# Ordering around the token-index copy and the indirect gather in the GpSimd expert fetch

A Trainium2 kernel in raw Bass, reviewed for correctness before it was run.

## The reference

~~~python
import math
import jax, jax.numpy as jnp
from jax import lax
import numpy as np
D_MODEL = 1024
BATCH = 1
SEQ = 256
DEPTH = 2
GRID_W = 64
CTX_LEN = 256
N_HEADS = D_MODEL // 128
HEAD_DIM = 64
V_DIM = 2 * HEAD_DIM
QK_WIDTH = N_HEADS * 2 * HEAD_DIM
V_WIDTH = N_HEADS * V_DIM
F_GROUPS = 4
F_WIDTH = D_MODEL // 2
F_GROUP_DIM = F_WIDTH // F_GROUPS
IN_WIDTH = 2 * QK_WIDTH + V_WIDTH + F_WIDTH
Q_BLOCK = 128
ROPE_THETA = 10000.0
ROPE_AXIS_DIM = HEAD_DIM // 2
ROPE_HALF = ROPE_AXIS_DIM // 2
ATTN_SCALE = HEAD_DIM ** -0.5
N_EXPERTS = 16
N_GROUPS = 4
EXPERTS_PER_GROUP = N_EXPERTS // N_GROUPS
TOP_K = 2
D_EXPERT = D_MODEL // 2
EPS = 1e-6
kernel_name = "hybrid_diffattn_fourier_groupmoe_dit"
def rmsnorm(x, g):
    xf = x.astype(jnp.float32)
    y = xf * lax.rsqrt(jnp.mean(xf * xf, axis=-1, keepdims=True) + EPS)
    return (y * g.astype(jnp.float32)).astype(x.dtype)
def ada_chunks(cond, w, b):
    m = jax.nn.silu(cond) @ w + b
    return jnp.split(m, 6, axis=-1)
def modulate(h, shift, scale):
    return h * (1 + scale) + shift
def axial_rope_tables(n_tokens):
    rows = n_tokens // GRID_W
    row = jnp.broadcast_to(jnp.arange(rows)[:, None], (rows, GRID_W)).reshape(-1)
    col = jnp.broadcast_to(jnp.arange(GRID_W)[None, :], (rows, GRID_W)).reshape(-1)
    inv = ROPE_THETA ** (-jnp.arange(ROPE_HALF, dtype=jnp.float32) / ROPE_HALF)
    ang = jnp.concatenate([row[:, None] * inv, col[:, None] * inv], axis=-1)
    return jnp.cos(ang), jnp.sin(ang)
def apply_axial_rope(x, cos, sin):
    S = x.shape[1]
    xs = x.astype(jnp.float32).reshape(*x.shape[:-1], 2, 2, ROPE_HALF)
    x1, x2 = xs[..., 0, :], xs[..., 1, :]
    c = cos.reshape(S, 2, ROPE_HALF)[None, :, None, None]
    s = sin.reshape(S, 2, ROPE_HALF)[None, :, None, None]
    out = jnp.stack([x1 * c - x2 * s, x1 * s + x2 * c], axis=-2)
    return out.reshape(x.shape).astype(x.dtype)
def diff_attend(q, k, v, lam):
    s = jnp.einsum('bqhmd,bkhmd->bhmqk', q, k, preferred_element_type=jnp.float32) * ATTN_SCALE
    p = jax.nn.softmax(s, axis=-1)
    a = p[:, :, 0] - lam * p[:, :, 1]
    o = jnp.einsum('bhqk,bkhe->bqhe', a.astype(v.dtype), v, preferred_element_type=jnp.float32)
    return o.astype(v.dtype)
def fourier_mix(f):
    B, L, _ = f.shape
    fg = f.astype(jnp.float32).reshape(B, L, F_GROUPS, F_GROUP_DIM)
    z = jnp.fft.fftn(fg, axes=(1, 3), norm="ortho").real
    return z.reshape(B, L, F_WIDTH).astype(f.dtype)
def split_proj(u):
    lead = u.shape[:-1]
    q = u[..., :QK_WIDTH].reshape(*lead, N_HEADS, 2, HEAD_DIM)
    k = u[..., QK_WIDTH:2 * QK_WIDTH].reshape(*lead, N_HEADS, 2, HEAD_DIM)
    v = u[..., 2 * QK_WIDTH:2 * QK_WIDTH + V_WIDTH].reshape(*lead, N_HEADS, V_DIM)
    f = u[..., 2 * QK_WIDTH + V_WIDTH:]
    return q, k, v, f
def merge_branches(h, o, f, lam_init, g_subln, w_attn_out, w_four_out, w_gate, b_gate, w_out):
    o = rmsnorm(o, g_subln) * (1.0 - lam_init)
    y_attn = o.reshape(*o.shape[:-2], V_WIDTH) @ w_attn_out
    y_four = fourier_mix(f) @ w_four_out
    gates = jax.nn.sigmoid((h @ w_gate + b_gate).astype(jnp.float32)).astype(h.dtype)
    g_attn, g_four = gates[..., :D_MODEL], gates[..., D_MODEL:]
    return (g_attn * y_attn + g_four * y_four) @ w_out
def token_mixer(h_lat, h_ctx, w_in, lam, lam_init, g_subln, w_attn_out, w_four_out,
                w_gate, b_gate, w_out, cos, sin, with_ctx_out):
    B, S, _ = h_lat.shape
    q_l, k_l, v_l, f_l = split_proj(h_lat @ w_in)
    q_l = apply_axial_rope(q_l, cos, sin)
    k_l = apply_axial_rope(k_l, cos, sin)
    if with_ctx_out:
        q_c, k_c, v_c, f_c = split_proj(h_ctx @ w_in)
    else:
        u_kv = h_ctx @ w_in[:, QK_WIDTH:2 * QK_WIDTH + V_WIDTH]
        k_c = u_kv[..., :QK_WIDTH].reshape(*u_kv.shape[:-1], N_HEADS, 2, HEAD_DIM)
        v_c = u_kv[..., QK_WIDTH:].reshape(*u_kv.shape[:-1], N_HEADS, V_DIM)
    k_all = jnp.concatenate([k_c, k_l], axis=1)
    v_all = jnp.concatenate([v_c, v_l], axis=1)
    n_blk = S // Q_BLOCK
    qb = q_l.reshape(B, n_blk, Q_BLOCK, N_HEADS, 2, HEAD_DIM).swapaxes(0, 1)
    o_l = lax.map(lambda qq: diff_attend(qq, k_all, v_all, lam), qb)
    o_l = o_l.swapaxes(0, 1).reshape(B, S, N_HEADS, V_DIM)
    out_l = merge_branches(h_lat, o_l, f_l, lam_init, g_subln, w_attn_out, w_four_out,
                           w_gate, b_gate, w_out)
    if with_ctx_out:
        o_c = diff_attend(q_c, k_c, v_c, lam)
        out_c = merge_branches(h_ctx, o_c, f_c, lam_init, g_subln, w_attn_out, w_four_out,
                               w_gate, b_gate, w_out)
        return out_l, out_c
    return out_l, None
def moe(h, w_router, b_router, w_e_gate, w_e_up, w_e_down):
    aff = jax.nn.sigmoid(jnp.matmul(h, w_router, preferred_element_type=jnp.float32))
    sel = aff + b_router.astype(jnp.float32)
    group_score = lax.top_k(sel.reshape(-1, N_GROUPS, EXPERTS_PER_GROUP), TOP_K)[0].sum(-1)
    g_idx = jnp.argmax(group_score, axis=-1)
    in_group = (jnp.arange(N_EXPERTS) // EXPERTS_PER_GROUP)[None, :] == g_idx[:, None]
    _, top_idx = lax.top_k(jnp.where(in_group, sel, -jnp.inf), TOP_K)
    w_top = jnp.take_along_axis(aff, top_idx, axis=-1)
    w_top = w_top / jnp.sum(w_top, axis=-1, keepdims=True)
    gates = jnp.einsum('nk,nke->ne', w_top,
                       jax.nn.one_hot(top_idx, N_EXPERTS, dtype=jnp.float32)).astype(h.dtype)
    y = jnp.zeros_like(h)
    for e in range(N_EXPERTS):
        he = jax.nn.silu(h @ w_e_gate[e]) * (h @ w_e_up[e])
        y = y + gates[:, e:e + 1] * (he @ w_e_down[e])
    return y
def setup_inputs(seed: int = 0) -> dict:
    key = jax.random.key(seed)
    ks = jax.random.split(key, 24)
    f32 = jnp.float32
    L, D = DEPTH, D_MODEL
    nrm = lambda k, shape, s: jax.random.normal(k, shape, f32) * s
    return {
        "x": nrm(ks[0], (BATCH, SEQ, D), 1.0),
        "c": nrm(ks[1], (BATCH, D), 1.0),
        "ctx": nrm(ks[2], (BATCH, CTX_LEN, D), 1.0),
        "c_ctx": nrm(ks[3], (D,), 1.0),
        "w_ada": nrm(ks[4], (L, D, 6 * D), 0.5 * D ** -0.5),
        "b_ada": nrm(ks[5], (L, 6 * D), 0.02),
        "g_norm1": 1.0 + nrm(ks[6], (L, D), 0.02),
        "w_in": nrm(ks[7], (L, D, IN_WIDTH), D ** -0.5),
        "lam_qk": nrm(ks[8], (L, 4, HEAD_DIM), 0.1),
        "g_subln": 1.0 + nrm(ks[9], (L, V_DIM), 0.02),
        "w_attn_out": nrm(ks[10], (L, V_WIDTH, D), V_WIDTH ** -0.5),
        "w_four_out": nrm(ks[11], (L, F_WIDTH, D), F_WIDTH ** -0.5),
        "w_gate": nrm(ks[12], (L, D, 2 * D), D ** -0.5),
        "b_gate": nrm(ks[13], (L, 2 * D), 0.02),
        "w_out": nrm(ks[14], (L, D, D), D ** -0.5),
        "g_norm2": 1.0 + nrm(ks[15], (L, D), 0.02),
        "w_router": nrm(ks[16], (D, N_EXPERTS), D ** -0.5),
        "b_router": nrm(ks[17], (N_EXPERTS,), 0.01),
        "w_e_gate": nrm(ks[18], (L, N_EXPERTS, D, D_EXPERT), D ** -0.5),
        "w_e_up": nrm(ks[19], (L, N_EXPERTS, D, D_EXPERT), D ** -0.5),
        "w_e_down": nrm(ks[20], (L, N_EXPERTS, D_EXPERT, D), D_EXPERT ** -0.5),
        "g_final": 1.0 + nrm(ks[21], (D,), 0.02),
    }
def reference(x, c, ctx, c_ctx, w_ada, b_ada, g_norm1, w_in, lam_qk, g_subln, w_attn_out,
              w_four_out, w_gate, b_gate, w_out, g_norm2, w_router, b_router,
              w_e_gate, w_e_up, w_e_down, g_final):
    B, S, D = x.shape
    cos, sin = axial_rope_tables(S)
    for i in range(DEPTH):
        last = i == DEPTH - 1
        lam_init = 0.8 - 0.6 * math.exp(-0.3 * i)
        lp = lam_qk[i].astype(jnp.float32)
        lam = jnp.exp(jnp.sum(lp[0] * lp[1])) - jnp.exp(jnp.sum(lp[2] * lp[3])) + lam_init
        sh1, sc1, ga1, sh2, sc2, ga2 = [m[:, None, :] for m in ada_chunks(c, w_ada[i], b_ada[i])]
        csh1, csc1, cga1, csh2, csc2, cga2 = ada_chunks(c_ctx, w_ada[i], b_ada[i])
        h_l = modulate(rmsnorm(x, g_norm1[i]), sh1, sc1)
        h_c = modulate(rmsnorm(ctx, g_norm1[i]), csh1, csc1)
        out_l, out_c = token_mixer(h_l, h_c, w_in[i], lam, lam_init, g_subln[i], w_attn_out[i],
                                   w_four_out[i], w_gate[i], b_gate[i], w_out[i], cos, sin,
                                   not last)
        x = x + ga1 * out_l
        h2_l = modulate(rmsnorm(x, g_norm2[i]), sh2, sc2)
        if last:
            y = moe(h2_l.reshape(-1, D), w_router, b_router, w_e_gate[i], w_e_up[i], w_e_down[i])
            x = x + ga2 * y.reshape(B, S, D)
        else:
            ctx = ctx + cga1 * out_c
            h2_c = modulate(rmsnorm(ctx, g_norm2[i]), csh2, csc2)
            toks = jnp.concatenate([h2_c, h2_l], axis=1)
            y = moe(toks.reshape(-1, D), w_router, b_router, w_e_gate[i], w_e_up[i],
                    w_e_down[i]).reshape(B, CTX_LEN + S, D)
            ctx = ctx + cga2 * y[:, :CTX_LEN]
            x = x + ga2 * y[:, CTX_LEN:]
    return rmsnorm(x, g_final)
_drawn_inputs = setup_inputs
def setup_inputs(seed=0):
    import zlib
    import numpy as np
    out = dict(_drawn_inputs(seed))
    spreads = {}
    factors = {'g_norm1': 4.028, 'lam_qk': 3.019, 'g_subln': 3.098, 'b_gate': 4.179, 'g_final': 2.75}
    for name, (base, spread) in spreads.items():
        noise = np.random.default_rng([zlib.crc32(name.encode()), seed]).standard_normal(out[name].shape)
        drawn = base * np.exp(spread * noise) if base else spread * noise
        out[name] = __import__('jax').numpy.asarray(drawn.astype(out[name].dtype))
    for name, factor in factors.items():
        out[name] = (out[name] * factor).astype(out[name].dtype)
    return out
~~~

## The kernel before

This version passed the check below.

Parts that the change does not touch are left out, as marked.

~~~python
import math
from contextlib import ExitStack
import numpy as np
import concourse.bass as bass
from concourse import mybir
F32 = mybir.dt.float32
F32R = mybir.dt.float32r
I32 = mybir.dt.int32
U32 = mybir.dt.uint32
ACT = mybir.ActivationFunctionType
ALU = mybir.AluOpType
AX = mybir.AxisListType
P = 128
D = 1024
KT = D // P
T = 512
SEQ = 256
DEPTH = 2
HEADS = 8
HD = 64
FW = D // 2
FG = FW // P
NE = 16
DE = D // 2
KE = DE // P
EPS = 1e-6
ATT_SCALE = HD ** -0.5
BIG = 3.0e38
CK = 2
CW = 512
RAW = 8
SPL = 4
AG = 6 * D // CW
AR = 4 * AG
CPAD = 2 * AR - 4
BANKS = 7
EXP_CHUNKS = 12
V_BADA, V_G1, V_G2, V_BG, V_SUB, V_GF, V_C = 0, 48, 56, 64, 80, 81, 89
V_ROWS = 105
C_ID, C_ONE, C_TRI = 0, 128, 256
C_RC, C_RS = 384, 640
C_CD = 896
C_CL, C_SL = 1152, 1664
C_KG, C_KE = 2176, 2180
C_IOTA, C_TOK = 2196, 2324
C_COLS = 2332
# ... lines 47 to 75 left out
            + [("V", 0), ("V", 1), ("GA", 0), ("GA", 1), ("WA", 0), ("WA", 1), ("WO", 0), ("WO", 1)])
def stream_of(layer):
    ada = [(("ADA", 0, g), ch) for g in range(4, 12) for ch in range(4)]
    ada += [(("ADA", 1, g), ch) for g in range(12) for ch in range(4)]
    out = []
    for n, s in enumerate(steps_of(layer)):
        for ch in range(4):
            out.append((s, ch))
            if layer == 0:
                take = 1 if n % 3 == 0 else 2
                out += ada[:take]
                ada = ada[take:]
    assert layer or not ada
    return out
def build(nc, x, c, ctx_tok, c_ctx, w_ada, b_ada, g_norm1, w_in, lam_qk, g_subln, w_attn_out,
          w_four_out, w_gate, b_gate, w_out, g_norm2, w_router, b_router, w_e_gate, w_e_up,
          w_e_down, g_final, consts, out):
    es = ExitStack()
    base = -(-nc.sbuf_base // 64) * 64
    at = [base]
    def place(nbytes):
        o = at[0]
        at[0] += -(-nbytes // 32) * 32
        assert at[0] <= nc.sbuf_usable_end, (at[0], nc.sbuf_usable_end)
        return o
    def view(name, shape, dt, offset):
        return nc.alloc_sbuf_tensor_at(name, shape, dt, offset=offset)
    KB = 1024
    o_raw, o_hi, o_lo = place(RAW * 4 * KB), place(SPL * 4 * KB), place(SPL * 4 * KB)
    raw = view("w_raw", [P, RAW, CK, CW], F32, o_raw)
    whi4 = view("w_hi", [P, SPL, CK, CW], F32R, o_hi)
    wlo4 = view("w_lo", [P, SPL, CK, CW], F32R, o_lo)
    cst = view("cst", [P, C_COLS], F32, place(C_COLS * 4))
    rX, rH, rQ, rV, rG = place(16 * KB), place(32 * KB), place(32 * KB), place(16 * KB), place(32 * KB)
    X = view("x_feat", [P, KT, T], F32, rX)
    E = view("att_e", [P, 2, 2, T], F32, rX)
    A = view("att_a", [P, 2, T], F32, rX + 8 * KB)
    AT = view("att_at", [P, 2, T], F32, rX + 12 * KB)
    Hhi = view("h_hi", [P, KT, T], F32R, rH)
    Hlo = view("h_lo", [P, KT, T], F32R, rH + 16 * KB)
    O = view("o_tok", [P, 4, HEADS, P], F32, rH)
    whi8 = view("w_hi_more", [P, SPL, CK, CW], F32R, rH)
    wlo8 = view("w_lo_more", [P, SPL, CK, CW], F32R, rH + 16 * KB)
    h2T = view("h2_feat", [P, KT, T], F32, rH)
    h2tok = view("h2_tok", [P, 4, D], F32, rH + 16 * KB)
    QK = view("qk", [P, 2 * HEADS, T], F32, rQ)
    Zhi = view("z_hi", [P, FG, T], F32R, rQ)
    Zlo = view("z_lo", [P, FG, T], F32R, rQ + 8 * KB)
    OThi = view("ot_hi", [P, KT, T], F32R, rQ)
    OTlo = view("ot_lo", [P, KT, T], F32R, rQ + 16 * KB)
    sq = view("sq", [P, 2, T], F32, rQ)
    std = view("std", [P, T], F32, rQ + 4 * KB)
    rinv = view("rinv", [P, T], F32, rQ + 6 * KB)
    xn = view("xn", [P, 2, T], F32, rQ + 8 * KB)
    hf = view("hf", [P, 2, T], F32, rQ + 12 * KB)
    xg = view("xg", [P, 2, D], F32, rQ)
    xhi = view("xg_hi", [P, KT, P], F32R, rQ + 8 * KB)
    xlo = view("xg_lo", [P, KT, P], F32R, rQ + 12 * KB)
    ytile = view("ytile", [P, 2, D], F32, rQ + 16 * KB)
    zrow = view("zrow", [P, D], F32, rQ + 28 * KB)
    pick = view("pick", [P, 4, NE, P], F32R, rG)
    outt = view("outt", [P, 2, D], F32, rG)
    V = view("v_tok", [P, 4, D], F32, rV)
    FT = view("f_feat", [P, FG, T], F32, rV)
    osq = view("o_sq", [P, 4, HEADS, P], F32, rV)
    ot32 = view("ot32", [P, 2, T], F32, rV)
    sg = view("sg", [P, DE], F32, rV)
    gu = view("gu", [P, DE], F32, rV + 2 * KB)
    he = view("he", [P, DE], F32, rV + 4 * KB)
    hehi = view("he_hi", [P, KE, P], F32R, rV + 6 * KB)
    helo = view("he_lo", [P, KE, P], F32R, rV + 8 * KB)
    hT32 = view("he32", [P, KE, P], F32, rV + 10 * KB)
    G = view("g_four", [P, KT, T], F32, rG)
    GA = view("g_attn", [P, KT, T], F32, rG + 16 * KB)
    Y = view("dft_y", [P, 2, FG, 2, 2 * P], F32, rG + 16 * KB)
    rt = view("rope_t", [P, 2, SEQ], F32, rG + 16 * KB)
    tok0 = view("tok0", [P, 4, D], F32, rG)
    y1 = view("y1", [P, 4, D], F32, rG)
    y2 = view("y2", [P, 4, D], F32, rG + 16 * KB)
    ada_row = [view("ada_row_h", [P, CW], F32, rH + 30 * KB), view("ada_row_v", [P, CW], F32, rV + 8 * KB)]
    ada_row.append(ada_row[0])
    xT32 = view("xT32", [P, KT, P], F32, rG)
    def small(name, shape, dt=F32):
        return view(name, shape, dt, place(int(np.prod(shape[1:])) * 4))
    vrow = view("vrow", [P, P], F32, rV)
    vrow1 = view("vrow1", [P, P], F32, rV + KB)
    vec = [small(f"vec{i}", [P, V_ROWS]) for i in range(DEPTH)]
    mod = [small(f"mod{i}", [P, 48, 2]) for i in range(DEPTH)]
    sc1 = [small(f"sc1_{i}", [P, KT, 2]) for i in range(DEPTH)]
    sc2 = [small(f"sc2_{i}", [P, KT, 2]) for i in range(DEPTH)]
    csig = small("csig", [P, 16])
    csil = small("csil", [P, 16])
    cond = small("cond", [P, KT, CPAD], F32R)
    wr = small("wr", [P, KT, NE])
    brb = small("brb", [P, NE])
    epst = small("epst", [P, 1])
    warmed = small("warmed", [P, 1])
    lamv = view("lamv", [P, 4 * DEPTH, HD], F32, rV + 2 * KB)
    lprod = view("lprod", [P, 2 * DEPTH, HD], F32, rV + 4 * KB)
    lsum = small("lsum", [P, 2 * DEPTH])
    lexp = small("lexp", [P, 2 * DEPTH])
    nlam = small("nlam", [P, DEPTH])
    gsub = small("gsub", [P, 1])
    amax = small("amax", [P, 2, 2])
    aneg = small("aneg", [P, 2, 2])
    asum = small("asum", [P, 2, 2])
    arec = small("arec", [P, 2, 2])
    arec1 = small("arec1", [P, 2])
    oss = small("oss", [P, 4 * HEADS])
    ostd = small("ostd", [P, 4 * HEADS])
    orin = small("orin", [P, 4 * HEADS])
    r_at = [rV]
    def passing(name, shape, dt=F32):
        o = r_at[0]
        r_at[0] += -(-int(np.prod(shape[1:])) * 4 // 32) * 32
        return view(name, shape, dt, o)
    affT = passing("affT", [P, T])
    aff = passing("aff", [P, 4, NE])
    sel = passing("sel", [P, 4, NE])
    pr = passing("pr", [P, 4, 4, 6])
    gsc = passing("gsc", [P, 4, 4])
    gmx = passing("gmx", [P, 4])
    geq = passing("geq", [P, 4, 4])
    ing = passing("ing", [P, 4, 4])
    msk = passing("msk", [P, 4, NE])
    ta = passing("ta", [P, 4, NE])
    tb = passing("tb", [P, 4, NE])
    tm = passing("tm", [P, 4])
    oh1 = passing("oh1", [P, 4, NE])
    oh2 = passing("oh2", [P, 4, NE])
    asg = passing("asg", [P, 4, NE])
    w12 = passing("w12", [P, 2, 4])
    wsum = passing("wsum", [P, 4])
    gates = small("gates", [P, 2, 4])
    rank = passing("rank", [P, 5, NE])
    cum = passing("cum", [P, 2, NE])
    off = passing("off", [P, 4, NE])
    mrank = passing("mrank", [P, 4, NE])
    start_f = passing("start_f", [P, NE])
    pos = passing("pos", [P, 4, NE])
    loc_f = passing("loc_f", [P, 2, 4])
    loc = small("loc", [P, 2, 4], U32)
    starts = small("starts", [P, NE], I32)
    tokr = small("tokr", [P, 4, 2], F32R)
    ids = small("ids", [P, NE], U32)
    after_wait = small("after_wait", [P, 1], U32)
    idn = small("idn", [P, 2], U32)
    most_f = passing("most_f", [P, 1])
    most = small("most", [P, 1], I32)
    ps = es.enter_context(nc.psum_tensor("ps", [P, 8, 512], F32))
    ROWS = 2 * T + 4 * P
    xkeep = nc.dram_tensor("xkeep", (P, KT * T), F32).ap()
    hbuf = nc.dram_tensor("hbuf", (T, D), F32).ap()
    hsort = nc.dram_tensor("hsort", (ROWS, D), F32).ap()
    ybuf = nc.dram_tensor("ybuf", (ROWS, D), F32).ap()
    def sem(name):
        return es.enter_context(nc.semaphore(name))
    def per_layer(*names):
        return [[sem(f"{name}_{i}") for i in range(DEPTH)] for name in names]
    raw_in = [sem(f"raw_in{i}") for i in range(RAW)]
    hi_ready, lo_ready, w_used = sem("hi_ready"), sem("lo_ready"), sem("w_used")
    cst_in, cst2_in, tok_in, small_in = sem("cst_in"), sem("cst2_in"), sem("tok_in"), sem("small_in")
    vec_in = [sem("vec0_in"), sem("vec1_in")]
    filled, pad_out = sem("filled"), sem("pad_out")
    tile_done = sem("tile_done")
    free_act, free_dve = sem("free_act"), sem("free_dve")
    dve_chain = sem("dve_chain")
    cond_sig, cond_sil, cond_hi, cond_ready = sem("cond_sig"), sem("cond_sil"), sem("cond_hi"), sem("cond_ready")
    ada_rows = sem("ada_rows")
    mod_a, mod_b = sem("mod_a"), sem("mod_b")
    n_sq, n_squ, n_xn, n_hf, n_hi, n_lo = (sem(f"n_{k}") for k in ("sq", "squ", "xn", "hf", "hi", "lo"))
    norms = {"n1_0": 0, "n2_0": 1, "n1_1": 2, "n2_1": 3, "nf": 4}
    x_kept, x_back, roped, z_hi = per_layer("x_kept", "x_back", "roped", "z_hi")
    lam_in, lam_s, lam_e = sem("lam_in"), sem("lam_s"), sem("lam_e")
    a_s, a_neg, a_exp, a_comb, a_tr, a_trc, a_pv, a_oc = (
        sem(f"a_{k}") for k in ("s", "neg", "exp", "comb", "tr", "trc", "pv", "oc"))
    o_sq, o_ss, o_std, o_nrm, ot_h, ot_l, m_f, m_h, m_l = per_layer(
        "o_sq", "o_ss", "o_std", "o_nrm", "ot_h", "ot_l", "m_f", "m_h", "m_l")
    rt_asg, rt_loc, h_out, e_out, y_free, f_sort = per_layer("rt_asg", "rt_loc", "h_out", "e_out", "y_free", "f_sort")
    picked, e_ids = sem("picked"), sem("e_ids")
    e_in = [sem("e_in_a"), sem("e_in_b")]
    e_xt, e_xh, e_xl, e_sig, e_gu, e_he, e_ht, e_hh, e_hl, e_ya, e_yd = (
        sem(f"e_{k}") for k in ("xt", "xh", "xl", "sig", "gu", "he", "ht", "hh", "hl", "ya", "yd"))
    f_go, f_in, f_dn, f_out, f_pe, f_act, f_dve = per_layer("f_go", "f_in", "f_dn", "f_out", "f_pe", "f_act", "f_dve")
    y_in = [sem(f"y_in{t}") for t in range(4)]
    y_sum = [sem(f"y_sum_{i}") for i in range(DEPTH)]
    out_ready, out_done = sem("out_ready"), sem("out_done")
    ahead = [1, 4]
    cs = lambda a, n: cst[:, a:a + n]
    ident, ones, tri = cs(C_ID, P), cs(C_ONE, P), cs(C_TRI, P)
    col0 = [0, SEQ]
    tiles = [[0, 1, 2, 3], [2, 3]]
    items = [[(h, q) for h in range(HEADS) for q in tiles[i]] for i in range(DEPTH)]
    first_item = [0, len(items[0])]
    keys = lambda q: SEQ if q < 2 else T
    def w_chunk(w, k0, n0):
        return w[k0 * P:(k0 + CK) * P, n0:n0 + CW].rearrange("(k p) n -> p k n", p=P)
    def chunk_of(i, s, ch):
        kind = s[0]
        if kind == "ADA":
            return w_chunk(w_ada[s[1]], CK * ch, CW * s[2])
        if kind == "WF":
            return w_chunk(w_four_out[i], CK * (ch % 2), CW * (ch // 2))
        w, n0 = {"F": (w_in[i], 3 * D), "GF": (w_gate[i], D), "QK": (w_in[i], 0), "V": (w_in[i], 2 * D),
                 "GA": (w_gate[i], 0), "WA": (w_attn_out[i], 0), "WO": (w_out[i], 0)}[kind]
        return w_chunk(w, CK * ch, n0 + CW * s[1])
    ADA_A = 16
    mix0, exp0 = [], []
    n = ADA_A
    for i in range(DEPTH):
        mix0.append(n)
        n += len(stream_of(i))
        exp0.append(n)
        n += NE * EXP_CHUNKS
    assert all(v % RAW == 0 for v in exp0)
    place_of = [{sc: mix0[i] + n for n, sc in enumerate(stream_of(i))} for i in range(DEPTH)]
    ADA_TURN = {("V", 0): 1, ("WA", 1): 2}
    ada_last = [ADA_A - 1] + [place_of[0][(("ADA", i, AG - 1), 3)] for i in range(DEPTH)]
    assert all(ada_last[p_] < place_of[0][(s, 0)] for s, p_ in ADA_TURN.items())
    plan, owner = {}, []
    def add_tile(key, by):
        plan[key] = len(owner)
        owner.append(by)
    dft = [[(s, g) for s in range(i, 2) for g in range(FG)] for i in range(DEPTH)]
    for k in range(KT):
        add_tile(("x0", k), "act" if k % 2 else "dve")
    add_tile(("vec", 0), "dve")
    for i in range(DEPTH):
        add_tile((i, "n1"), "act")
        if i == 0:
            add_tile(("ada", 0), "dve")
            add_tile(("vec", 1), "dve")
        for s in steps_of(i):
            if i == 0 and s in ADA_TURN:
                add_tile(("ada", ADA_TURN[s]), "dve")
            if s == ("GF", 0):
                for sg_ in dft[i]:
                    add_tile((i, "Y") + sg_, "act")
            if s == ("GF", 1):
                for sg_ in dft[i]:
                    add_tile((i, "Z") + sg_, "dve")
            if s == ("WA", 0):
                for h in range(HEADS):
                    add_tile((i, "OT", h), "dve")
            if s == ("WO", 1):
                add_tile((i, "n2"), "act")
            for t in range(8 if s[0] == "WF" else 4):
                add_tile((i, s[0], s[1], t), "dve" if s[0] in ("WF", "WA", "WO") else "act")
        add_tile((i, "log"), "act")
        add_tile((i, "aff"), "dve")
        for t in tiles[i]:
            for half in range(2):
                add_tile((i, "h2", t, half), "act")
        add_tile((i, "rank"), "dve")
        for g in range(4):
            add_tile((i, "ids", g), "dve")
        for k in range(KT):
            add_tile((i, "yT", k), "dve")
    add_tile(("nf",), "act")
    for t in range(2):
        for half in range(2):
            add_tile(("out", t, half), "act" if half else "dve")
    finish = {key: plan[(key[0], "WO", 1, 3)] + 0.5 if key[1:] == ("n2",) else t for key, t in plan.items()}
    done_at, signals = {}, 0
    for key in sorted(plan, key=finish.get):
        i = key[0]
        if key[1:] and key[1] in ("F", "GF", "WF", "QK", "V", "GA", "WA", "WO") and key[3] % 4 == 3:
            last = 3 if key[1] != "WF" else 1 + 2 * (key[3] // 4)
            done_at[key] = (w_used, place_of[i][(key[1:3], last)] + 1)
        else:
            signals += 1
            done_at[key] = (tile_done, signals)
    def bank(key):
        return ps[:, plan[key] % BANKS, :]
    def emptied(t):
        by = owner[t]
        return (free_act if by == "act" else free_dve), sum(1 for o in owner[:t + 1] if o == by)
    def take_tile(eng, key):
        t = plan[key]
        if t >= BANKS:
            s, v = emptied(t - BANKS)
            eng.wait_ge(s, v)
    def wait_tile(eng, key):
        eng.wait_ge(*done_at[key])
    def wait_emptied(eng, key):
        eng.wait_ge(*emptied(plan[key]))
    def wait_all_emptied(eng, key):
        for by, s_ in (("act", free_act), ("dve", free_dve)):
            eng.wait_ge(s_, sum(1 for o in owner[:plan[key] + 1] if o == by))
    def scaled(n, it, per):
        return n if it is None else n + it * per
    def raw_value(n, it, per):
        v = 16 * (n // RAW + 1)
        return v if it is None else v + it * (16 * (per // RAW))
    def load(sp, n, src, it=None, per=0):
        if it is not None or n >= RAW:
            sp.wait_ge(lo_ready, scaled(n - RAW + 1, it, per))
        sp.dma_start(raw[:, n % RAW, :, :], src).then_inc(raw_in[n % RAW], 16)
    def in_experts(n):
        return any(exp0[i] <= n < exp0[i] + NE * EXP_CHUNKS for i in range(DEPTH))
    def ring(n):
        return 2 * SPL if in_experts(n) else SPL
    def whi(n):
        r = n % ring(n)
        return (whi4 if r < SPL else whi8)[:, r % SPL, :, :]
    def wlo(n):
        r = n % ring(n)
        return (wlo4 if r < SPL else wlo8)[:, r % SPL, :, :]
    def split_hi(act, n, it=None, per=0):
        act.wait_ge(raw_in[n % RAW], raw_value(n, it, per))
        if it is not None or n >= SPL:
            act.wait_ge(w_used, scaled(n - ring(n) + 1, it, per))
        act.activation(whi(n), raw[:, n % RAW, :, :], ACT.Copy).then_inc(hi_ready, 1)
    def split_lo(dve, n, it=None, per=0):
        dve.wait_ge(hi_ready, scaled(n + 1, it, per))
        dve.tensor_tensor(wlo(n), raw[:, n % RAW, :, :], whi(n).bitcast(F32), ALU.subtract).then_inc(lo_ready, 1)
    def product(pe, acc, sh, sl, mh, ml, first, last):
        pe.matmul(acc, sh, mh, start=first, stop=False, skip_group_check=True)
        pe.matmul(acc, sh, ml, start=False, stop=False, skip_group_check=True)
        return pe.matmul(acc, sl, mh, start=False, stop=last, skip_group_check=True)
    def load_vectors(eng, i):
        rows = [(V_C, c[0], 8), (V_C + 8, c_ctx, 8), (V_BADA, b_ada[i], 48), (V_G1, g_norm1[i], 8),
                (V_G2, g_norm2[i], 8), (V_BG, b_gate[i], 16), (V_SUB, g_subln[i], 1), (V_GF, g_final, 8)]
        for r, src, k in rows:
            eng.dma_start((vrow, vrow1)[i][r:r + k, :], src.rearrange("(k p) -> k p", p=P)).then_inc(vec_in[i], 16)
    block = es.enter_context(nc.Block())
    @block.sync
    def _(sp):
        sp.dma_start(cst[:, 0:C_TRI], consts[:, 0:C_TRI]).then_inc(cst_in, 16)
        for s_, src in enumerate((ctx_tok, x)):
            sp.dma_start(tok0[:, 2 * s_:2 * s_ + 2, :], src[0].rearrange("(t p) n -> p t n", p=P)).then_inc(tok_in, 16)
        load_vectors(sp, 0)
        for n in range(ADA_A):
            load(sp, n, w_chunk(w_ada[0], CK * (n % 4), CW * (n // 4)))
        sp.dma_start(cst[:, C_TRI:], consts[:, C_TRI:]).then_inc(cst2_in, 16)
        for i in range(DEPTH):
            for n, (s, ch) in enumerate(stream_of(i)):
                load(sp, mix0[i] + n, chunk_of(i, s, ch))
            nb = exp0[i]
            def weights(n, w, e, it=None):
                for ch in range(4):
                    k, cc = (ch % 2, ch // 2) if w is w_e_down else (ch, 0)
                    load(sp, n + ch, w_chunk(w[i, e], CK * k, CW * cc), it, 24)
            for e in range(2):
                weights(nb + 8 * e, w_e_gate, e)
                weights(nb + 8 * e + 4, w_e_up, e)
            with sp.Fori(0, NE // 2 - 1) as it:
                for j in range(2):
                    weights(nb + 16 + 12 * j, w_e_down, 2 * it + j, it)
                    weights(nb + 20 + 12 * j, w_e_gate, 2 * it + j + 2, it)
                    weights(nb + 24 + 12 * j, w_e_up, 2 * it + j + 2, it)
            for e in (NE - 2, NE - 1):
                weights(nb + EXP_CHUNKS * NE - 4 * (NE - e), w_e_down, e)
            sp.wait_ge(rt_loc[i], 1)
            over = sp.value_load(most[0:1, 0:1], min_val=0, max_val=T)
            nt = len(tiles[i])
            with sp.If(over > P):
                sp.wait_ge(lo_ready, exp0[i] + NE * EXP_CHUNKS)
                with sp.Fori(0, NE) as e:
                    first = sp.value_load(starts[0:1, bass.ds(e, 1)], min_val=0, max_val=2 * T)
                    for r in range(nt):
                        k = e * nt + r
                        sp.wait_ge(f_go[i], k + 1)
                        sp.dma_start(xg[:, 0, :], hsort[bass.ds(first + r * P, P), :]).then_inc(f_in[i], 16)
                        for m, w in enumerate((w_e_gate, w_e_up)):
                            sp.dma_start(raw[:, 4 * m:4 * m + 4, :, :].rearrange("p s k n -> p (s k) n"),
                                         w[i, e].rearrange("(k p) n -> p k n", p=P)).then_inc(f_in[i], 16)
                        sp.wait_ge(f_pe[i], k * 4 + 2)
                        sp.dma_start(raw[:, 0:4, :, :].rearrange("p s k n -> p (s k n)").rearrange("p (k n) -> p k n", n=D),
                                     w_e_down[i, e].rearrange("(k p) n -> p k n", p=P)).then_inc(f_dn[i], 16)
                        sp.wait_ge(f_dve[i], k * 5 + 5)
                        sp.dma_start(ybuf[bass.ds(first + r * P, P), :], ytile[:, 0, :]).then_inc(f_out[i], 16)
                        sp.wait_ge(f_out[i], (k + 1) * 16)
                        sp.sem_inc(f_go[i], 1)
        sp.wait_ge(out_ready, 4)
        sp.dma_start(out[0].rearrange("(t p) n -> p t n", p=P), outt[:, :, :]).then_inc(out_done, 16)
        sp.wait_ge(out_done, 16)
    @block.gpsimd
    def _(pool):
        pool.memset(cond[:, :, :].bitcast(F32), 0.0).then_inc(filled, 1)
        pool.memset(epst[:, :], EPS).then_inc(filled, 1)
        pool.memset(zrow[:, :], 0.0).then_inc(filled, 1)
        load_vectors(pool, 1)
        pool.dma_start(lamv[:, :, :], lam_qk.rearrange("(a l) m d -> a (l m) d", a=1).to_broadcast([P, 4 * DEPTH, HD])).then_inc(lam_in, 16)
        pool.dma_start(wr[:, :, :], w_router.rearrange("(k p) n -> p k n", p=P)).then_inc(small_in, 16)
        pool.dma_start(brb[:, :], b_router.rearrange("(a n) -> a n", a=1).to_broadcast([P, NE])).then_inc(small_in, 16)
        pool.wait_ge(filled, 3)
        pool.wait_ge(n_lo, KT)
        for r in range(T // P, ROWS // P):
            pool.dma_start(hsort[r * P:(r + 1) * P, :], zrow[:, :]).then_inc(pad_out, 16)
        for i in range(DEPTH):
            wait_all_emptied(pool, (i, "n1"))
            pool.wait_ge(roped[i], 1)
            pool.dma_start(xkeep, X[:, :, :].rearrange("p k t -> p (k t)")).then_inc(x_kept[i], 16)
            pool.wait_ge(x_kept[i], 16)
            pool.wait_ge(a_oc, first_item[i] + len(items[i]))
            pool.dma_start(X[:, :, :].rearrange("p k t -> p (k t)"), xkeep).then_inc(x_back[i], 16)
            pool.wait_ge(h_out[i], 16 * len(tiles[i]))
            wait_emptied(pool, (i, "ids", 0))
            pool.sem_inc(y_free[i], 2)
            def first_row(e):
                return pool.value_load(starts[0:1, bass.ds(e, 1)], min_val=0, max_val=2 * T)
            def fetch(e, j):
                pool.tensor_copy(idn[:, j:j + 1], ids[:, bass.ds(e, 1)]).then_inc(e_ids, 1)
                pool.wait_ge(e_ids, NE * i + e + 1)
                pool.tensor_copy(after_wait[:, :], idn[:, j:j + 1])
                pool.indirect_dma_start(xg[:, j, :], None, hbuf,
                                        bass.IndirectOffsetOnAxis(ap=idn[:, j:j + 1], axis=0)).then_inc(e_in[j], 16)
            def store(e, j, first=False):
                pool.wait_ge(e_ya, NE * i + e + 1)
                pool.wait_ge(e_yd, NE * i + e + 1)
                if not first:
                    pool.wait_ge(e_out[i], e * 16)
                    pool.sem_inc(y_free[i], 1)
                pool.dma_start(ybuf[bass.ds(first_row(e), P), :], ytile[:, j, :]).then_inc(e_out[i], 16)
            def refetch(e, j):
                pool.wait_ge(e_xt, NE * i + e - 1)
                fetch(e, j)
            fetch(0, 0)
            fetch(1, 1)
            refetch(2, 0)
            refetch(3, 1)
            wait_emptied(pool, (i, "ids", 3))
            pool.wait_ge(rt_loc[i], 1)
            store(0, 0, first=True)
            with pool.Fori(0, NE // 2 - 2) as it:
                for j in range(2):
                    refetch(2 * it + 4 + j, j)
                    store(2 * it + 1 + j, 1 - j)
            for e in range(NE - 3, NE):
                store(e, e % 2)
            pool.wait_ge(e_out[i], NE * 16)
            over = pool.value_load(most[0:1, 0:1], min_val=0, max_val=T)
            with pool.If(over > P):
                if i == 0:
                    pool.wait_ge(pad_out, 16 * (ROWS // P - T // P))
                for t in tiles[i]:
                    pool.dma_start(y1[:, t, :], hbuf[t * P:(t + 1) * P, :]).then_inc(f_sort[i], 16)
                pool.wait_ge(f_sort[i], 16 * len(tiles[i]))
                for s in range(2):
                    for t in tiles[i]:
                        pool.indirect_dma_start(hsort, bass.IndirectOffsetOnAxis(ap=loc[:, s, t:t + 1], axis=0),
                                                y1[:, t, :], None).then_inc(f_sort[i], 16)
                pool.wait_ge(f_sort[i], 48 * len(tiles[i]))
                pool.sem_inc(f_go[i], 1)
                pool.wait_ge(f_out[i], 16 * NE * len(tiles[i]))
            for t in tiles[i]:
                for s, dst in enumerate((y1, y2)):
                    pool.indirect_dma_start(dst[:, t, :], None, ybuf[0:2 * P * len(tiles[i]), :],
                                            bass.IndirectOffsetOnAxis(ap=loc[:, s, t:t + 1], axis=0)).then_inc(y_in[t], 16)
    @block.tensor
    def _(pe):
        def turn_vectors(i, src):
            take_tile(pe, ("vec", i))
            pe.wait_ge(vec_in[i], 16 * 8)
            pe.transpose(bank(("vec", i))[:, 0:V_ROWS], src[0:V_ROWS, :], ident[0:V_ROWS, 0:V_ROWS]).then_inc(tile_done, 1)
        pe.wait_ge(cst_in, 16)
        pe.wait_ge(tok_in, 32)
        for k in range(KT):
            take_tile(pe, ("x0", k))
            for t in range(4):
                m = pe.transpose(bank(("x0", k))[:, t * P:(t + 1) * P], tok0[:, t, k * P:(k + 1) * P], ident)
            m.then_inc(tile_done, 1)
        turn_vectors(0, vrow)
        def ada_chunk(n, g, ch, first, last):
            pe.wait_ge(lo_ready, n + 1)
            for k in range(CK):
                kt = CK * ch + k
                at_g = cond[:, kt, AR - 4 - 4 * g:2 * AR - 4 - 4 * g]
                pe.matmul(ps[0:AR, 7, :], at_g, whi(n)[:, k, :], start=first and k == 0, stop=False, skip_group_check=True)
                m = pe.matmul(ps[0:AR, 7, :], at_g, wlo(n)[:, k, :], start=False, stop=last and k == CK - 1,
                              skip_group_check=True)
            m.then_inc(w_used, 1)
        def ada_turn(part):
            take_tile(pe, ("ada", part))
            pe.wait_ge(ada_rows, part + 1)
            for ct in range(4):
                m = pe.transpose(bank(("ada", part))[:, ct * AR:(ct + 1) * AR], ada_row[part][0:AR, ct * P:(ct + 1) * P],
                                 ident[0:AR, 0:AR])
            m.then_inc(tile_done, 1)
        def norm_sum(name, key, c0, ks=range(KT)):
            o = KT * norms[name]
            if ks[0] == 0:
                take_tile(pe, key)
            for k in ks:
                pe.wait_ge(n_sq, o + k + 1)
                m = pe.matmul(bank(key)[:, c0:T], ones, sq[:, k % 2, c0:T], start=k == 0, stop=k == KT - 1)
                m.then_inc(n_squ if k < KT - 1 else tile_done, 1)
        def by_weights(n, ch, keys_, c0, moving, chunks):
            pe.wait_ge(lo_ready, n + 1)
            for k in range(CK):
                kt = CK * ch + k
                for ct in range(4):
                    if kt == 0:
                        take_tile(pe, keys_[ct])
                    wcol = slice(ct * P, (ct + 1) * P)
                    m = product(pe, bank(keys_[ct])[:, c0:T], whi(n)[:, k, wcol], wlo(n)[:, k, wcol],
                                moving[0][:, kt, c0:T], moving[1][:, kt, c0:T], kt == 0, kt == CK * chunks - 1)
                    if kt == CK * chunks - 1 and ct < 3:
                        m.then_inc(tile_done, 1)
            m.then_inc(w_used, 1)
        def by_tokens(n, ch, keys_):
            pe.wait_ge(lo_ready, n + 1)
            for k in range(CK):
                kt = CK * ch + k
                for t in range(4):
                    if kt == 0:
                        take_tile(pe, keys_[t])
                    tc = slice(t * P, (t + 1) * P)
                    m = product(pe, bank(keys_[t])[:, :], Hhi[:, kt, tc], Hlo[:, kt, tc], whi(n)[:, k, :], wlo(n)[:, k, :],
                                kt == 0, kt == KT - 1)
                    if kt == KT - 1 and t < 3:
                        m.then_inc(tile_done, 1)
            m.then_inc(w_used, 1)
        def dft_channels(i):
            for s, g in dft[i]:
                key = (i, "Y", s, g)
                take_tile(pe, key)
                wait_emptied(pe, (i, "F", 0, g))
                for t in range(2):
                    c0 = s * SEQ + t * P
                    m = pe.matmul(bank(key)[:, t * 2 * P:(t + 1) * 2 * P], FT[:, g, c0:c0 + P], cs(C_CD, 2 * P),
                                  start=True, stop=True, skip_group_check=True)
                m.then_inc(tile_done, 1)
        def dft_tokens(i):
            for s, g in dft[i]:
                key = (i, "Z", s, g)
                take_tile(pe, key)
                wait_emptied(pe, (i, "Y", s, g))
                for t in range(2):
                    pe.matmul(bank(key)[:, 0:SEQ], Y[:, s, g, t, 0:P], cs(C_CL + t * SEQ, SEQ), start=t == 0, stop=False)
                    m = pe.matmul(bank(key)[:, 0:SEQ], Y[:, s, g, t, P:2 * P], cs(C_SL + t * SEQ, SEQ), start=False,
                                  stop=t == 1)
                m.then_inc(tile_done, 1)
        def attention(i):
            wait_all_emptied(pe, (i, "GA", 1, 3))
            pe.wait_ge(roped[i], 2 * HEADS)
            pe.wait_ge(ada_rows, 3)
            its, f = items[i], first_item[i]
            for j in range(len(its) + 3):
                if j < len(its):
                    h, q = its[j]
                    if j >= 2:
                        pe.wait_ge(a_exp, 2 * (f + j - 1))
                    for m_ in range(2):
                        d = slice(m_ * HD, (m_ + 1) * HD)
                        m = pe.matmul(ps[:, 2 * (j % 2) + m_, 0:keys(q)], QK[d, h, q * P:(q + 1) * P],
                                      QK[d, HEADS + h, 0:keys(q)], start=True, stop=True)
                    m.then_inc(a_s, 1)
                t = j - 2
                if 0 <= t < len(its):
# ... lines 627 to 659 left out
        for i in range(DEPTH):
# ... lines 661 to 798 left out
            pe.wait_ge(e_yd, cb + NE)
            over = pe.value_load(most[0:1, 0:1], min_val=0, max_val=T)
            with pe.If(over > P):
                with pe.Fori(0, NE * len(tiles[i])) as r:
# ... lines 803 to 843 left out
    def _(act):
# ... lines 845 to 968 left out
        for i in range(DEPTH):
# ... lines 970 to 1055 left out
            result(n + 8, NE - 1, 1)
            over = act.value_load(most[0:1, 0:1], min_val=0, max_val=T)
            with act.If(over > P):
                with act.Fori(0, NE * len(tiles[i])) as r:
# ... lines 1060 to 1069 left out
    def _(dve):
# ... lines 1071 to 1312 left out
        for i in range(DEPTH):
# ... lines 1314 to 1391 left out
            result(n + 8, NE - 1, 1)
            over = dve.value_load(most[0:1, 0:1], min_val=0, max_val=T)
            with dve.If(over > P):
                with dve.Fori(0, NE * len(tiles[i])) as r:
# ... lines 1396 to 1424 left out
_INS = ["x", "c", "ctx", "c_ctx", "w_ada", "b_ada", "g_norm1", "w_in", "lam_qk", "g_subln", "w_attn_out",
        "w_four_out", "w_gate", "b_gate", "w_out", "g_norm2", "w_router", "b_router", "w_e_gate", "w_e_up",
        "w_e_down", "g_final"]
def kernel(**inputs):
# ... lines 1429 to 1432 left out
    for name in _INS:
        a = np.ascontiguousarray(inputs[name])
        arrays[f"in_{name}"] = a
        args.append(nc.dram_tensor(f"in_{name}", a.shape, mybir.dt.from_np(a.dtype), kind="ExternalInput").ap())
    arrays["in_consts"] = constants()
    args.append(nc.dram_tensor("in_consts", (P, C_COLS), F32, kind="ExternalInput").ap())
    o = nc.dram_tensor("out_x", (1, SEQ, D), F32, kind="ExternalOutput").ap()
# ... lines 1440 to 1443 left out
~~~

## The change

The expert fetch on GpSimd copies one column of `ids` into a two-slot index buffer `idn` and then issues an indirect gather of that expert's rows from `hbuf`. The earlier version put a scratch `tensor_copy` into `after_wait` between the semaphore wait and the gather. This version drops that scratch tile and brackets the copy with bounded register loads of the same `idn` slot. One load comes before the slot is overwritten and one comes after `e_ids` is reached, so that the queue has read the slot before going on.

~~~diff
--- before.py
+++ after.py
@@ -217,9 +217,8 @@
     loc = small("loc", [P, 2, 4], U32)
     starts = small("starts", [P, NE], I32)
     tokr = small("tokr", [P, 4, 2], F32R)
     ids = small("ids", [P, NE], U32)
-    after_wait = small("after_wait", [P, 1], U32)
     idn = small("idn", [P, 2], U32)
     most_f = passing("most_f", [P, 1])
     most = small("most", [P, 1], I32)
     ps = es.enter_context(nc.psum_tensor("ps", [P, 8, 512], F32))
@@ -475,11 +474,12 @@
             pool.sem_inc(y_free[i], 2)
             def first_row(e):
                 return pool.value_load(starts[0:1, bass.ds(e, 1)], min_val=0, max_val=2 * T)
             def fetch(e, j):
+                pool.value_load(idn[0:1, j:j + 1], min_val=0, max_val=T)
                 pool.tensor_copy(idn[:, j:j + 1], ids[:, bass.ds(e, 1)]).then_inc(e_ids, 1)
                 pool.wait_ge(e_ids, NE * i + e + 1)
-                pool.tensor_copy(after_wait[:, :], idn[:, j:j + 1])
+                pool.value_load(idn[0:1, j:j + 1], min_val=0, max_val=T)
                 pool.indirect_dma_start(xg[:, j, :], None, hbuf,
                                         bass.IndirectOffsetOnAxis(ap=idn[:, j:j + 1], axis=0)).then_inc(e_in[j], 16)
             def store(e, j, first=False):
                 pool.wait_ge(e_ya, NE * i + e + 1)
~~~

## The check

The check is the build for the chip, then a run in the instruction-level simulator with its race detector on. The run must end, and the outputs must be finite and agree with the reference within bounds. The ways it can end:

A. it passes
B. a data race: two accesses to the same memory (SBUF, PSUM or DRAM) that nothing orders, a PSUM bank conflict among them
C. a semaphore race: a wait that different increments can meet, or an increment or clear that is not ordered with a wait and can change what the wait sees
D. deadlock or hang: instructions wait on each other for ever, whether the build finds the cycle, the simulator stops, or the run times out
E. NaN or inf turns up in an output or on the way
F. wrong values: finite, but they differ from the reference by more than the check allows
G. a read of memory that was never written or still holds another tile's data, or an access out of bounds
H. the build refuses the kernel: no space, an operand or instruction that the hardware rules do not allow, or a check of the builder such as low-precision accumulation
I. the chip stops the program with an error

## The review, before the run

**Semaphore counts.** `e_ids` still rises once per fetch. The fetches are 0 to 3 outside the loop, then `2 * it + 4 + j` for six trips of two, which gives 4 to 15. That is 16 per layer, so `pool.wait_ge(e_ids, NE * i + e + 1)` is met by the increment just issued. The new lines touch no semaphore. `e_in`, `e_out`, `y_free` and `e_xt` keep their counts, and the 16 stores (0, 1 to 12, 13 to 15) are unchanged. No new wait means no new cycle.

**Reuse of `idn`.** Slot j is used again by expert e+2. `refetch` waits `e_xt >= NE * i + e - 1`, so expert e-2 has been transposed. Its gather has therefore landed and its indices are consumed before the copy overwrites the slot. In layer 1, `fetch(0, 0)` and `fetch(1, 1)` come after all of layer 0's stores, so those gathers have finished too. The added loads only read, and on the same queue.

**Copy to gather.** The Trainium skill's GPSIMD Engine Reference says consecutive Pool instructions do not order the eight cores against each other. The `e_ids` wait is therefore needed, and it remains. Replacing the scratch copy with a register load leaves the wait in front of the gather. A race would need the detector to demand an engine instruction between wait and DMA, which is possible but unlikely.

**Second load.** `idn[0:1, j:j+1]` has been written and waited for by then. It should hold a token number, with hbuf having T = 512 rows, so `max_val=T` should hold.

**First load.** This is the place that deserves the least trust. The new first line of `fetch` is `pool.value_load(idn[0:1, j:j+1], min_val=0, max_val=T)`. It stands before `pool.tensor_copy(idn[:, j:j + 1], ids[:, bass.ds(e, 1)])`, the only visible writer of `idn`.

- Trace layer 0, `fetch(0, 0)`: nothing has written column 0. `fetch(1, 1)` does the same for column 1.
- `idn = small("idn", [P, 2], U32)` has its own place and aliases no region such as rV or rQ, so no earlier data lies there.
- GpSimd's memsets cover only `cond`, `epst` and `zrow`. None touches `idn`.
- The simulator's memory there is NaN. Any fp32 NaN with a clear sign, read as uint32, is at least 0x7F800001 = 2139095041. The declared bound is 512.
- A check of initialised bytes or a runtime check of the bound stops at this instruction, before any expert row is fetched.
- From `refetch(2, 0)` on the slot holds an older valid index, and layer 1 finds layer 0's last indices. Only the first use of each slot is bad.

The loaded value is discarded. If the load is a plain register move with compile-time bounds only, or is removed as dead, the run would go on with unchanged results. That is the main route to a pass.

**Build.** Twelve call sites of `fetch` (six per layer) each carry two register loads, so 24 loads are added on GpSimd. If registers were never returned, the file could run out. Their results are dropped at once, so this is a small risk. Removing `after_wait` frees 32 bytes and moves later small tiles by an aligned amount. Nothing else in the shown code names it.

**Numerics and shapes.** The gather's operands, its index AP, `xg[:, j, :]` and the expert arithmetic are the same. No value loaded by the new lines reaches an output.

Chances: A 16%, B 6%, C 1%, D 3%, E 1%, F 1%, G 62%, H 6%, I 4%.

Forecast: G.

## The result

The version read memory that it had not written, or went out of bounds.

~~~text
RuntimeError: Attempt to read data for sbuf tensor idn_161 (id: 118) accessed memory that's uninitialized
~~~

## The repair

A later version passed the same check. Against the failing version:

~~~diff
--- before.py
+++ after.py
@@ -245,19 +245,19 @@
     n_sq, n_squ, n_xn, n_hf, n_hi, n_lo = (sem(f"n_{k}") for k in ("sq", "squ", "xn", "hf", "hi", "lo"))
     norms = {"n1_0": 0, "n2_0": 1, "n1_1": 2, "n2_1": 3, "nf": 4}
     x_kept, x_back, roped, z_hi = per_layer("x_kept", "x_back", "roped", "z_hi")
     lam_in, lam_s, lam_e = sem("lam_in"), sem("lam_s"), sem("lam_e")
     a_s, a_neg, a_exp, a_comb, a_tr, a_trc, a_pv, a_oc = (
         sem(f"a_{k}") for k in ("s", "neg", "exp", "comb", "tr", "trc", "pv", "oc"))
     o_sq, o_ss, o_std, o_nrm, ot_h, ot_l, m_f, m_h, m_l = per_layer(
         "o_sq", "o_ss", "o_std", "o_nrm", "ot_h", "ot_l", "m_f", "m_h", "m_l")
     rt_asg, rt_loc, h_out, e_out, y_free, f_sort = per_layer("rt_asg", "rt_loc", "h_out", "e_out", "y_free", "f_sort")
-    picked, e_ids = sem("picked"), sem("e_ids")
+    picked, e_ids, fetching = sem("picked"), sem("e_ids"), sem("fetching")
     e_in = [sem("e_in_a"), sem("e_in_b")]
     e_xt, e_xh, e_xl, e_sig, e_gu, e_he, e_ht, e_hh, e_hl, e_ya, e_yd = (
         sem(f"e_{k}") for k in ("xt", "xh", "xl", "sig", "gu", "he", "ht", "hh", "hl", "ya", "yd"))
     f_go, f_in, f_dn, f_out, f_pe, f_act, f_dve = per_layer("f_go", "f_in", "f_dn", "f_out", "f_pe", "f_act", "f_dve")
     y_in = [sem(f"y_in{t}") for t in range(4)]
     y_sum = [sem(f"y_sum_{i}") for i in range(DEPTH)]
     out_ready, out_done = sem("out_ready"), sem("out_done")
     ahead = [1, 4]
     cs = lambda a, n: cst[:, a:a + n]
@@ -469,22 +469,21 @@
             pool.wait_ge(x_kept[i], 16)
             pool.wait_ge(a_oc, first_item[i] + len(items[i]))
             pool.dma_start(X[:, :, :].rearrange("p k t -> p (k t)"), xkeep).then_inc(x_back[i], 16)
             pool.wait_ge(h_out[i], 16 * len(tiles[i]))
             wait_emptied(pool, (i, "ids", 0))
             pool.sem_inc(y_free[i], 2)
             def first_row(e):
                 return pool.value_load(starts[0:1, bass.ds(e, 1)], min_val=0, max_val=2 * T)
             def fetch(e, j):
-                pool.value_load(idn[0:1, j:j + 1], min_val=0, max_val=T)
                 pool.tensor_copy(idn[:, j:j + 1], ids[:, bass.ds(e, 1)]).then_inc(e_ids, 1)
                 pool.wait_ge(e_ids, NE * i + e + 1)
-                pool.value_load(idn[0:1, j:j + 1], min_val=0, max_val=T)
+                pool.sem_inc(fetching, 1)
                 pool.indirect_dma_start(xg[:, j, :], None, hbuf,
                                         bass.IndirectOffsetOnAxis(ap=idn[:, j:j + 1], axis=0)).then_inc(e_in[j], 16)
             def store(e, j, first=False):
                 pool.wait_ge(e_ya, NE * i + e + 1)
                 pool.wait_ge(e_yd, NE * i + e + 1)
                 if not first:
                     pool.wait_ge(e_out[i], e * 16)
                     pool.sem_inc(y_free[i], 1)
                 pool.dma_start(ybuf[bass.ds(first_row(e), P), :], ytile[:, j, :]).then_inc(e_out[i], 16)
~~~

## Which parts matter

Each of these was run through the same check:

- only the part of the repair at lines 254 to 254 (from `picked, e_ids = sem("picked"), sem("e_ids")`) of the failing version: read memory that it had not written, or went out of bounds, as before

## Why

**The fault.** The change puts `pool.value_load(idn[0:1, j:j+1], min_val=0, max_val=T)` at the top of `fetch`. It stands in front of `pool.tensor_copy(idn[:, j:j + 1], ids[:, bass.ds(e, 1)])`, the only line printed that writes `idn`. On the first use of each slot the read therefore comes before any write.

**Order of events.** GpSimd starts layer 0, passes its waits and reaches `pool.sem_inc(y_free[i], 2)`. It then calls `fetch(0, 0)`.

1. The first load reads partition 0 of column 0 of `idn`. Nothing has written it. `idn = small("idn", [P, 2], U32)` is placed on its own and overlaps no region such as rV or rQ. The GpSimd memsets cover only `cond`, `epst` and `zrow`.
2. The simulator refuses the read: "Attempt to read data for sbuf tensor idn_161 (id: 118) accessed memory that's uninitialized".
3. The copy, the wait on `e_ids` and the gather come later in the same call.

`fetch(1, 1)` would repeat this for column 1. From `refetch(2, 0)` on, the slot holds an older index, and layer 1 finds the last indices of layer 0. Only two executions of the first load have this fault.

The message names the tensor and no line. It still points to the first load, since the second follows the copy into the same slot and `pool.wait_ge(e_ids, NE * i + e + 1)`. The version before the change read all of `idn[:, j:j + 1]` at that second place, by `pool.tensor_copy(after_wait[:, :], idn[:, j:j + 1])`, and passed.

The declared bound `max_val=T` is not what the message reports. It speaks only of uninitialised memory.

**The repair.** It has two places. One declares a semaphore: `picked, e_ids, fetching = sem("picked"), sem("e_ids"), sem("fetching")`. Run alone, that line left the failure as it was, so it cures nothing by itself. It is there so that the other place can name `fetching`.

The other place is inside `fetch`. Deleting the first load removes the only read that precedes the write. That is a cure and does not merely silence the check: each remaining read of a slot follows a copy into it and a wait on that copy. Nothing useful is lost, because the loaded value was dropped.

Replacing the second load by `pool.sem_inc(fetching, 1)` has nothing to do with the uninitialised read. No printed line waits on `fetching`. The increment stands where the scratch copy stood in the first version, between the wait and `pool.indirect_dma_start`.

**What is not settled.** The deletion of the first load and the replacement of the second were not run apart. The smallest edit that the evidence supports against this read is to delete the first load and keep everything else (not run). Whether the race detector, or anything else, would object to the second load in that place is not shown, because the run stopped earlier. It is also not shown whether anything at all is needed between the wait and the gather.

## On a chip

Probably little harm, resting on the code: the first load would return whatever bytes the slot held, the value is discarded, and the copy and the wait still come before the gather. Whether a stale word outside the declared range of 0 to `T` would be acted on at run time on a chip is shown nowhere above.

## The review in hindsight

The forecast was right, and the deciding step was to ask of the new first line who had written `idn` before it. The review named the `tensor_copy` below it as the only visible writer, found that the memsets leave `idn` alone, and noted that its own placement gives it no older data. It then separated the first use of each slot from later uses, which kept the loop trips and layer 1 from hiding the case.

It left open whether uninitialised bytes or the bound would stop the load; the tool named the former. It also gave 16% to a pass, mainly by way of a load that is harmless or removed as dead; the run shows that this load, though its result is unused, was executed and checked.

## What to carry to other kernels

When a change adds a read of a reused buffer ahead of its write, check the first trip apart from the rest: later trips find old data there, the first finds none. A register load counts as a read even if its value is thrown away, and the simulator checks it. If only the position of an instruction matters, pick one that touches no memory, such as a `sem_inc`, or read something known to be written and waited for; neither such an increment nor such a read stands in for a wait on the writer's semaphore.
